# A change to a kernel

A Trainium2 kernel in Tile for eight cores. Each change is traced through the code before it is run; then its result is given, and at the end why.

## The inputs

From the reference program:

~~~python
D_MODEL = 1024
BATCH = 1
SEQ = 512
DEPTH = 2
HEAD_DIM = 64
BLK = 128
NEG = -1e30
RMS_EPS = 1e-6
FOX_HEADS = 8
DIL_HEADS = 8
DIL_BRANCHES = ((128, 1), (512, 4), (2048, 16))
MLA_HEADS = 8
MLA_Q_RANK = 384
MLA_KV_RANK = 256
MLA_NOPE = 64
MLA_ROPE = 32
MLA_V = 64
ROPE_THETA = 10000.0
SWA_Q_HEADS = 8
SWA_KV_HEADS = 2
SWA_WINDOW = 128
N_GROUPS = 4
EXPERTS_PER_GROUP = 8
N_EXPERTS = N_GROUPS * EXPERTS_PER_GROUP
EXPERT_TOPK = 2
D_EXPERT = 256
EVEN_SPLIT = [FOX_HEADS * HEAD_DIM] * 3 + [FOX_HEADS] + [DIL_HEADS * HEAD_DIM] * 3
EVEN_IN = sum(EVEN_SPLIT)
EVEN_MIX = (FOX_HEADS + DIL_HEADS) * HEAD_DIM
ODD_SPLIT = [MLA_Q_RANK, MLA_KV_RANK, MLA_ROPE, SWA_Q_HEADS * HEAD_DIM, SWA_KV_HEADS * HEAD_DIM, SWA_KV_HEADS * HEAD_DIM]
ODD_IN = sum(ODD_SPLIT)
ODD_MIX = MLA_HEADS * MLA_V + SWA_Q_HEADS * HEAD_DIM
N_EVEN = (DEPTH + 1) // 2
N_ODD = DEPTH // 2
kernel_name = "hybrid_fox_dilated_mla_swa_hmoe"
F32 = jnp.float32
~~~

The reference program's inputs, by name, type and shape, before any split over the cores:

~~~text
x: bfloat16 [1, 512, 1024]
attn_norm: bfloat16 [2, 1024]
ffn_norm: bfloat16 [2, 1024]
final_norm: bfloat16 [1024]
e_w_in: bfloat16 [1, 1024, 3080]
e_b_f: bfloat16 [1, 8]
e_w_out: bfloat16 [1, 1024, 1024]
o_w_in: bfloat16 [1, 1024, 1440]
o_q_norm: bfloat16 [1, 384]
o_kv_norm: bfloat16 [1, 256]
o_w_uq: bfloat16 [1, 384, 768]
o_w_ukv: bfloat16 [1, 256, 1024]
o_sinks: bfloat16 [1, 8]
o_w_out: bfloat16 [1, 1024, 1024]
moe_w_group: bfloat16 [2, 1024, 4]
moe_b_group: bfloat16 [2, 4]
moe_w_router: bfloat16 [2, 1024, 32]
moe_b_router: bfloat16 [2, 32]
moe_w_gate: bfloat16 [2, 4, 8, 1024, 256]
moe_w_up: bfloat16 [2, 4, 8, 1024, 256]
moe_w_down: bfloat16 [2, 4, 8, 256, 1024]
~~~

## The kernel

This version passes the check below. Parts that the changes do not touch are left out, as marked.

~~~python
import numpy as np
import ml_dtypes
import concourse.bass as bass
from concourse import mybir
BF = mybir.dt.bfloat16
HF = mybir.dt.float16
F32 = mybir.dt.float32
U32 = mybir.dt.uint32
ACTF = mybir.ActivationFunctionType
ALU = mybir.AluOpType
AX = mybir.AxisListType
ALL8 = ("core_a", "core_b", "hbm")
GROUPS = [list(range(8))]
P = 128
CAP = 64
NEG = -1e30
EPS = 1e-6
QSC = 96.0 ** -0.5
def input_shard_spec():
    return {
        "e_b_f": (None, ALL8),
        "o_sinks": (None, ALL8),
        "o_w_uq": (None, None, ALL8),
        "o_w_ukv": (None, None, ALL8),
        "moe_w_gate": (None, ("core_a", "core_b"), "hbm", None, None),
        "moe_w_up": (None, ("core_a", "core_b"), "hbm", None, None),
        "moe_w_down": (None, ("core_a", "core_b"), "hbm", None, None),
    }
# ... lines 29 to 65 left out
def _rope():
    inv = 10000.0 ** (-np.arange(0, 32, 2, dtype=np.float64) / 32)
    ang = np.arange(512)[:, None] * inv[None, :]
    return np.cos(ang), np.sin(ang)
def _f32_tables():
# ... lines 71 to 81 left out
    for n, a in cols.items():
        off[n] = (c, a.shape[1])
        c += a.shape[1]
        parts.append(np.asarray(a, np.float32))
    return np.concatenate(parts, 1).astype(np.float32), off
def _slope_rows():
    t = np.arange(512)
    r = np.zeros((8, 3, 512), np.float32)
    for h in range(8):
        s = 2.0 ** -(h + 1)
        r[h, 0] = s * (t // 256) * 256
        r[h, 1] = s * (t % 256)
    return r.astype(np.float16)
def kernel(tc, ins, outs):
    nc = tc.nc
# ... lines 97 to 106 left out
    pos_np = (2.0 ** -(np.arange(8) + 1))[:, None, None] * (np.arange(4)[None, None, :] * P + np.arange(P)[None, :, None])
    idb_d = nc.inline_tensor(np.eye(P).astype(ml_dtypes.bfloat16), name="identbt")
    pos_d = nc.inline_tensor(pos_np.astype(np.float32), name="slopepos")
    x = ins["x"]
    from contextlib import ExitStack
    with ExitStack() as st:
        cp = st.enter_context(tc.sbuf_pool(name="cp", bufs=1))
        wp = st.enter_context(tc.sbuf_pool(name="wp", bufs=1))
        bp = st.enter_context(tc.sbuf_pool(name="bp", bufs=3))
        ap = st.enter_context(tc.sbuf_pool(name="ap", bufs=1))
        kp = st.enter_context(tc.sbuf_pool(name="kp", bufs=2))
        sp = st.enter_context(tc.sbuf_pool(name="sp", bufs=2))
        pp = st.enter_context(tc.psum_pool(name="pp", bufs=7))
        wmp = st.enter_context(tc.psum_pool(name="wmp", bufs=1))
        ET = mybir.EngineType
        st.enter_context(tc.manual_schedule(engines={ET.SP, ET.PE}))
        def ps(shape, dt=F32, name="ps"):
            return pp.tile(shape, dt, name=name, tag="ps")
        def warm(n, rhs, w=None):
            wt = wmp.tile([P, 512], F32, name="warm", tag="warm")
            for _ in range(n):
                nc.tensor.matmul(wt[:], lhsT=(w or identh)[:], rhs=rhs, start=True, stop=True)
        gate_n = [0]
        def sp_gate(src):
            d = nc.dram_tensor("gate%d" % gate_n[0], [1, 1], src.dtype)
            gate_n[0] += 1
            nc.sync.dma_start(out=d[:, :], in_=src)
        def big(shape, dt, name):
            return bp.tile(shape, dt, name=name, tag="big")
        pre = cp.tile([P, 8], F32, name="pre")
        nc.vector.memset(pre[:], 0.0)
        nc.scalar.activation(pre[:, 4:8], pre[:, 0:4], ACTF.Exp)
        xt = big([P, 4, 1024], BF, "xt")
        for i in range(4):
            nc.sync.dma_start(out=xt[:, i, :], in_=x[0, i * P:(i + 1) * P, :])
        identb = cp.tile([P, P], BF, name="identb")
        nc.scalar.dma_start(out=identb[:], in_=idb_d[:, :])
        g0b = cp.tile([P, 8], BF, name="g0b")
        nc.scalar.dma_start(out=g0b[:], in_=ins["attn_norm"][0].rearrange("(k p) -> p k", p=P))
        g0 = cp.tile([P, 8], F32, name="g0")
        nc.gpsimd.tensor_copy(g0[:], g0b[:])
        identh = cp.tile([P, P], HF, name="identh")
        nc.gpsimd.tensor_copy(identh[:], identb[:])
        onesf = cp.tile([P, P], F32, name="onesf")
        nc.gpsimd.memset(onesf[:], 1.0)
        w0 = wp.tile([P, 8, 385], BF, name="w0", tag="w0")
        win = ins["e_w_in"][0]
        bfb = cp.tile([P, 1], BF, name="bfb")
        cb = cp.tile([P, cb_np.shape[1]], BF, name="cb")
        for c, base in ((6, 1536), (0, 0), (1, 1544), (2, 512), (3, 2056), (None, 0), (4, 1024), (5, 2568)):
            if c is None:
                nc.sync.dma_start(out=bfb[:], in_=ins["e_b_f"][0].partition_broadcast(P))
                nc.sync.dma_start(out=cb[:], in_=cb_d[:, :])
                continue
            if c == 6:
                src = win[:, bass.ds(pid + base, 1)]
                dst = w0[:, :, 384:385]
            else:
                src = win[:, bass.ds(pid * 64 + base, 64)]
                dst = w0[:, :, c * 64:(c + 1) * 64]
            nc.sync.dma_start(out=dst, in_=src.rearrange("(k p) c -> p k c", p=P))
        cf = cp.tile([P, cf_np.shape[1]], F32, name="cf")
        def C(n, a=0, b=None):
            o, w = cbo[n]
            return cb[:, o + a:o + (w if b is None else b)]
        def CF(n):
            o, w = cfo[n]
            return cf[:, o:o + w]
        ident = C("ident")
        xo = ap.tile([P, 512], BF, name="xo")
        for h in range(2):
            nc.sync.dma_start(out=xo[h * 64:(h + 1) * 64, :], in_=x[0, bass.ds(pid * 64, 64), h * 512:(h + 1) * 512])
        qa = [ap.tile([P, 512], HF, name="qa%d" % h) for h in range(2)]
        ka = [ap.tile([P, 512], HF, name="ka%d" % h) for h in range(2)]
        nc.vector.memset(qa[0][64:67, :], 16.0)
        nc.vector.memset(qa[1][64:67, :], 1.0)
        nc.sync.dma_start(out=ka[1][64:67, :], in_=slope_d[bass.ds(pid, 1), :, :].rearrange("a r t -> (a r) t"))
        wo_t = [wp.tile([P, 8, 1024], BF, name="wo%d" % l, tag="wo") for l in range(1)]
        def load_wo(wt, src):
            for hh in range(2):
                for half in range(2):
                    nc.sync.dma_start(
                        out=wt[half * 64:(half + 1) * 64, :, hh * 512:(hh + 1) * 512],
                        in_=src[half * 512:(half + 1) * 512, hh * 512:(hh + 1) * 512].rearrange("(r p) d -> p r d", p=64))
        load_wo(wo_t[0], ins["e_w_out"][0])
        def moe_small(l):
            wr_b = cp.tile([P, 8, 40], BF, name="wrb%d" % l)
            nc.gpsimd.memset(wr_b[:, :, 4:8], 0.0)
            nc.sync.dma_start(out=wr_b[:, :, 0:4], in_=ins["moe_w_group"][l].rearrange("(k p) c -> p k c", p=P))
            nc.sync.dma_start(out=wr_b[:, :, 8:40], in_=ins["moe_w_router"][l].rearrange("(k p) c -> p k c", p=P))
            gf = cp.tile([P, 8], BF, name="gf%d" % l)
            nc.sync.dma_start(out=gf[:], in_=ins["ffn_norm"][l].rearrange("(k p) -> p k", p=P))
            wr = cp.tile([P, 8, 40], F32, name="wr%d" % l)
            nc.gpsimd.tensor_tensor(out=wr[:], in0=wr_b[:], in1=gf[:].unsqueeze(2).to_broadcast([P, 8, 40]), op=ALU.mult)
            bb = cp.tile([64, 40], BF, name="bb%d" % l)
            nc.gpsimd.memset(bb[:, 4:8], -3e38)
            nc.sync.dma_start(out=bb[:, 0:4], in_=ins["moe_b_group"][l].partition_broadcast(64))
            nc.sync.dma_start(out=bb[:, 8:40], in_=ins["moe_b_router"][l].partition_broadcast(64))
            gf32 = cp.tile([P, 8], F32, name="gff%d" % l)
            nc.gpsimd.tensor_copy(gf32[:], gf[:])
            return wr, bb, gf32
        def gbc(src, name):
            g = cp.tile([P, 512], BF, name=name)
            for h in range(2):
                nc.sync.dma_start(out=g[h * 64:(h + 1) * 64, :], in_=src[h * 512:(h + 1) * 512].partition_broadcast(64))
            return g
        def expert_loads(l):
            res, up, down = [], [], []
            for e in range(4):
                t = [wp.tile([P, 8, 256], BF, name="wg%d_%d" % (l, e), tag="wg%d" % e),
                     wp.tile([P, 8, 256], BF, name="wu%d_%d" % (l, e), tag="wu%d" % e),
                     wp.tile([P, 2, 1024], BF, name="wd%d_%d" % (l, e), tag="wd%d" % e)]
                res.append(t)
                for n, dst, lst in (("moe_w_gate", t[0], up), ("moe_w_up", t[1], up), ("moe_w_down", t[2], down)):
                    lst.append(lambda n=n, dst=dst, e=e: nc.sync.dma_start(out=dst[:], in_=ins[n][l, 0, e].rearrange("(k p) f -> p k f", p=P)))
            return res, up, down
        ms = [moe_small(0)]
        nc.sync.dma_start(out=cf[:], in_=cf_d[:, :])
        iou = cp.tile([64, 32], U32, name="iou")
# ... lines 226 to 230 left out
        invn = cp.tile([P, 1], F32, name="invn")
        nc.gpsimd.memset(invn[0:64, :], 1.0 / 384)
        nc.gpsimd.memset(invn[64:128, :], 1.0 / 256)
        negh = cp.tile([P, 4], F32, name="negh")
        nc.gpsimd.memset(negh[:], -0.5)
        def pow_rsqrt(dst, src):
            nc.gpsimd.tensor_tensor(out=dst, in0=src, in1=negh[0:src.shape[0], 0:src.shape[-1]], op=ALU.pow)
        warm(4, identb[:].unsqueeze(1).to_broadcast([P, 4, P]), identb)
        hT = big([P, 8, 512], BF, "hT")
        w0h = big([P, 8, 385], HF, "w0h")
        ss = sp.tile([P, 4], F32, name="ss")
        rs = sp.tile([P, 4], F32, name="rs")
        def square(i, eng):
            junk = kp.tile([P, 1024], BF, name="junk")
            if eng:
                nc.scalar.activation(junk[:], xt[:, i, :], ACTF.Square, accum_out=ss[:, i:i + 1])
            else:
                nc.vector.scalar_tensor_tensor(out=junk[:], in0=xt[:, i, :], scalar=1.0, in1=xt[:, i, :], op0=ALU.mult, op1=ALU.mult, accum_out=ss[:, i:i + 1])
        def scale_w(c, w, eng):
            eng.tensor_tensor(out=w0h[:, :, c:c + w], in0=w0[:, :, c:c + w], in1=g0b[:].unsqueeze(2).to_broadcast([P, 8, w]), op=ALU.mult)
        for i2 in range(2):
            square(i2 * 2, 1)
            square(i2 * 2 + 1, 0 if i2 == 0 else 1)
            tps = []
            for k2 in range(4):
                t = ps([P, 2, 256], BF, "tp")
                for kk in range(2):
                    for i in range(2):
                        k = k2 * 2 + kk
                        nc.tensor.transpose(t[:, kk, i * P:(i + 1) * P], xt[:, i2 * 2 + i, k * P:(k + 1) * P], identb[:])
                dst = hT[:, k2 * 2:k2 * 2 + 2, i2 * 256:(i2 + 1) * 256]
                if k2 == 3:
                    nc.scalar.copy(dst, t[:])
                else:
                    nc.vector.tensor_copy(dst, t[:])
        scale_w(384, 1, nc.gpsimd)
        mm_ = sp.tile([P, 4], F32, name="mm_")
        nc.vector.tensor_scalar(out=mm_[:], in0=ss[:], scalar1=1.0 / 1024, scalar2=EPS, op0=ALU.mult, op1=ALU.add)
        pow_rsqrt(rs[:], mm_[:])
        for k in range(8):
            nc.vector.tensor_scalar_mul(w0h[:, k, 0:256], w0[:, k, 0:256], g0[:, k:k + 1])
        for k in range(8):
            if k % 2:
                nc.vector.tensor_scalar_mul(w0h[:, k, 256:384], w0[:, k, 256:384], g0[:, k:k + 1])
            else:
                nc.scalar.activation(w0h[:, k, 256:384], w0[:, k, 256:384], ACTF.Copy, scale=g0[:, k:k + 1])
        zp = ps([P, 4], F32, "zp")
        for i in range(4):
            for k in range(8):
                nc.tensor.matmul(zp[:, i:i + 1], lhsT=hT[:, k, i * P:(i + 1) * P], rhs=w0h[:, k, 384:385], start=k == 0, stop=k == 7)
        dg = ap.tile([P, 4, P], F32, name="dg", tag="hf")
        for i in range(4):
            nc.vector.tensor_scalar(out=dg[:, i, :], in0=identb[:], scalar1=rs[:, i:i + 1], scalar2=None, op0=ALU.mult)
        qkp = []
        for t in range(2):
            q = ps([P, 512], F32, "qk")
            for k in range(8):
                nc.tensor.matmul(q[:], lhsT=w0h[:, k, t * P:(t + 1) * P], rhs=hT[:, k, :], start=k == 0, stop=k == 7)
            qkp.append(q)
            if t == 0:
                rbp = ps([P, 512], F32, "rbp")
                nc.tensor.matmul(rbp[:], lhsT=onesf[:], rhs=dg[:].rearrange("p i t -> p (i t)"), start=True, stop=True)
                rbc = ap.tile([P, 512], F32, name="rbc", tag="G0")
                nc.vector.tensor_copy(rbc[:], rbp[:])
        for h in (1, 0):
            sl_ = slice(h * 64, (h + 1) * 64)
            nc.vector.scalar_tensor_tensor(out=qa[h][0:64, :], in0=qkp[0][sl_, :], scalar=0.125, in1=rbc[sl_, :], op0=ALU.mult, op1=ALU.mult)
            nc.vector.tensor_tensor(out=ka[h][0:64, :], in0=qkp[1][sl_, :], in1=rbc[sl_, :], op=ALU.mult)
        zt = sp.tile([P, 4], F32, name="zt")
        nc.vector.tensor_tensor(out=zt[:], in0=zp[:], in1=rs[:], op=ALU.mult)
        nc.vector.tensor_scalar(out=zt[:], in0=zt[:], scalar1=bfb[:], scalar2=None, op0=ALU.add)
        vt = ap.tile([P, 4, P], HF, name="vt")
        for i in range(4):
            v = ps([P, P], F32, "v")
            for k in range(8):
                nc.tensor.matmul(v[:], lhsT=hT[:, k, i * P:(i + 1) * P], rhs=w0h[:, k, 256:384], start=k == 0, stop=k == 7)
            nc.scalar.activation(vt[:, i, :], v[:], ACTF.Copy, scale=rs[:, i:i + 1])
        az = sp.tile([P, 4], F32, name="az")
        nc.vector.scalar_tensor_tensor(out=az[:], in0=zt[:], scalar=-1.0, in1=zt[:], op0=ALU.mult, op1=ALU.min)
        ez = sp.tile([P, 4], F32, name="ez")
        nc.scalar.activation(ez[:], az[:], ACTF.Exp)
        lz = sp.tile([P, 4], F32, name="lz")
        nc.scalar.activation(lz[:], ez[:], ACTF.Ln, bias=1.0)
        nc.scalar.activation(pre[:, 4:8], lz[:], ACTF.Exp)
        mz = sp.tile([P, 4], F32, name="mz")
        nc.vector.tensor_scalar(out=mz[:], in0=zt[:], scalar1=-1.0, scalar2=0.0, op0=ALU.mult, op1=ALU.max)
        nlf = sp.tile([P, 4], F32, name="nlf")
        nc.vector.tensor_add(nlf[:], mz[:], lz[:])
        def split3(dst, src, n):
            r1 = sp.tile([P, 4], F32, name="r1")
            r2 = sp.tile([P, 4], F32, name="r2")
            nc.vector.tensor_copy(dst[:, :, 0], src)
            nc.vector.tensor_sub(r1[:, :n], src, dst[:, :, 0])
            nc.vector.tensor_copy(dst[:, :, 1], r1[:, :n])
            nc.vector.tensor_sub(r2[:, :n], r1[:, :n], dst[:, :, 1])
            nc.vector.tensor_copy(dst[:, :, 2], r2[:, :n])
        l3 = sp.tile([P, 4, 3], BF, name="l3")
        split3(l3, nlf[:], 4)
        def attend_all(jobs, OT, eng_of, hooks):
            n_jobs = len(jobs)
            st_ = [dict() for _ in jobs]
            def stage_s(t):
                J = jobs[t]
                i, j0 = J["i"], J["j0"]
                n = (i + 1 - j0) * P
                S = ps([P, 512], F32, "S")
                nc.tensor.matmul(S[:, :n], lhsT=J["Q"][0:J["kd"], i * P:(i + 1) * P], rhs=J["K"][0:J["kd"], j0 * P:(i + 1) * P], start=True, stop=True)
                for (m, a, b) in J["masks"]:
                    nc.tensor.matmul(S[:, a:b], lhsT=ident, rhs=m, start=False, stop=True, skip_group_check=True)
                st_[t]["S"], st_[t]["n"] = S, n
            def stage_max(t):
                J, S, n = jobs[t], st_[t]["S"], st_[t]["n"]
                nm = ap.tile([P, 1], F32, name="nm", bufs=4)
                nc.vector.tensor_reduce(out=nm[:], in_=S[:, :n], axis=AX.X, op=ALU.max, negate=True)
                if J["sink"] is not None:
                    nm2 = ap.tile([P, 1], F32, name="nm2", bufs=4)
                    nc.vector.tensor_scalar(out=nm2[:], in0=nm[:], scalar1=J["sink"][1], scalar2=None, op0=ALU.min)
                    nm = nm2
                st_[t]["nm"] = nm
            def stage_exp(t):
                J, S, n, nm = jobs[t], st_[t]["S"], st_[t]["n"], st_[t]["nm"]
                pb = ap.tile([P, 512], HF, name="pb", bufs=4)
                den = ap.tile([P, 2], F32, name="den", bufs=4)
                nc.scalar.activation(pb[:, :n], S[:, :n], ACTF.Exp, bias=nm[:], accum_out=den[:, 0:1])
                if J["sink"] is not None:
                    nc.scalar.activation(den[:, 1:2], J["sink"][0], ACTF.Exp, bias=nm[:])
                st_[t]["pb"], st_[t]["den"] = pb, den
            def stage_norm(t):
                J, den = jobs[t], st_[t]["den"]
                if J["sink"] is not None:
                    nc.vector.tensor_scalar(out=den[:, 0:1], in0=den[:, 0:1], scalar1=den[:, 1:2], scalar2=None, op0=ALU.add)
                rc = ap.tile([P, 1], F32, name="rc", bufs=4)
                nc.vector.reciprocal(rc[:], den[:, 0:1])
                st_[t]["rc"] = rc
            def stage_t(t):
                J, n, pb = jobs[t], st_[t]["n"], st_[t]["pb"]
                pt = ps([P, 512], HF, "pt")
                for j in range(n // P):
                    nc.tensor.transpose(pt[:, j * P:(j + 1) * P], pb[:, j * P:(j + 1) * P], identh[:])
                st_[t]["pt"] = pt
            def stage_cp(t):
                n, pt = st_[t]["n"], st_[t]["pt"]
                pts = ap.tile([P, 512], HF, name="pts", bufs=3)
                if eng_of(t):
                    nc.scalar.copy(pts[:, :n], pt[:, :n])
                else:
                    nc.vector.tensor_copy(pts[:, :n], pt[:, :n])
                st_[t]["pts"] = pts
            def stage_pv(t):
                J, n, pts = jobs[t], st_[t]["n"], st_[t]["pts"]
                o = ps([P, 64], F32, "o")
                nb = n // P
                for j in range(nb):
                    nc.tensor.matmul(o[:], lhsT=pts[:, j * P:(j + 1) * P], rhs=J["v"](j + J["j0"]), start=j == 0, stop=j == nb - 1)
                h = J["half"] * 64
                nc.vector.tensor_scalar_mul(ob[:, J["i"], h:h + 64], o[:], st_[t]["rc"][:])
            def stage_out(t):
                J = jobs[t]
                if not J["last"]:
                    return
                i = J["i"]
                ot = ps([P, P], HF, "ot")
                nc.tensor.transpose(ot[:], ob[:, i, :], identh[:])
                nc.scalar.copy(OT[:, i * P:(i + 1) * P], ot[:])
            ob = ap.tile([P, 4, P], HF, name="ob")
            Q0 = jobs[0]["Q"][:, :] if jobs[0]["kd"] == P else identh[:].unsqueeze(1).to_broadcast([P, 4, P])
            with tc.manual_schedule(engines={ET.DVE, ET.Activation}):
                ok = lambda t: 0 <= t < n_jobs
                ok = lambda t: 0 <= t < n_jobs
                stage_s(0)
                for s_ in range(n_jobs + 4):
                    if ok(s_ + 1):
                        stage_s(s_ + 1)
                    if ok(s_):
                        stage_max(s_)
                        stage_exp(s_)
                    if ok(s_ - 2):
                        stage_norm(s_ - 2)
                        stage_t(s_ - 2)
                        stage_cp(s_ - 2)
                    if s_ in hooks:
                        hooks[s_]()
                    warm(1, Q0)
                    if ok(s_ - 3):
                        stage_pv(s_ - 3)
                    if ok(s_ - 4):
                        stage_out(s_ - 4)
        def a2a_o(OT):
            oall = ap.tile([P, 8, 64], HF, name="oall")
            with tc.collective(replica_groups=GROUPS, shared_outs=[oall[:]], sems=1) as cc:
                (r,) = cc.sems
                cc.remote_dma_broadcast_einops(oall[:], OT[:].rearrange("p (s u) -> p s u", s=8), remote_sem=r, rearrange="R p S u -> S p R u")
                cc.wait_inc(r, 16, acquire=[oall[:]])
            return oall
        def wout(oall, wt, res):
            y = ps([P, 512], F32, "wo")
            for r in range(8):
                for h in range(2):
                    nc.tensor.matmul(y[h * 64:(h + 1) * 64, :], lhsT=oall[:, r, :], rhs=wt[:, r, h * 512:(h + 1) * 512], start=r == 0, stop=r == 7)
            hn = ap.tile([P, 512], F32, name="hres", bufs=2)
            nc.vector.tensor_add(hn[:], y[:], res)
            return hn
        def rstd_of(h):
            junk = kp.tile([P, 512], BF, name="junk2", bufs=1)
            s1 = sp.tile([P, 1], F32, name="s1")
            nc.scalar.activation(junk[:], h[:], ACTF.Square, accum_out=s1[:])
            s2 = ps([P, 1], F32, "s2")
            nc.tensor.matmul(s2[:], lhsT=CF("pair"), rhs=s1[:], start=True, stop=True)
            m = sp.tile([P, 1], F32, name="m2")
            nc.vector.tensor_scalar(out=m[:], in0=s2[:], scalar1=1.0 / 1024, scalar2=EPS, op0=ALU.mult, op1=ALU.add)
            r = sp.tile([P, 1], F32, name="r2_")
            pow_rsqrt(r[:], m[:])
            return r
        def normed(h, g, dt, name):
            r = rstd_of(h)
            o = ap.tile([P, 512], dt, name=name)
            nc.vector.scalar_tensor_tensor(out=o[:], in0=h[:], scalar=r[:], in1=g[:], op0=ALU.mult, op1=ALU.mult)
            return o, r
        def moe_slots(l, hall, gat, gfn, pos, Y, ST, after_g):
            G0 = ap.tile([P, 4, 4, CAP], BF, name="G0")
            G = ap.tile([P, 4, 4, CAP], HF, name="G")
            GG = ap.tile([P, 4, 4, CAP], BF, name="GG")
            for j in range(4):
                nc.vector.tensor_tensor(out=G0[:, j], in0=C("iota1").unsqueeze(1).to_broadcast([P, 4, CAP]), in1=pos[:, j, :].unsqueeze(2).to_broadcast([P, 4, CAP]), op=ALU.is_equal)
                nc.scalar.activation(G[:, j], G0[:, j], ACTF.Copy, scale=gat[:, j, 4:5])
            for j in range(4):
                nc.gpsimd.tensor_tensor(out=GG[:, j], in0=G0[:, j], in1=gat[:, j, 0:4].unsqueeze(2).to_broadcast([P, 4, CAP]), op=ALU.mult)
            after_g()
            XT = ap.tile([P, 8, 4 * CAP], HF, name="XT")
# ... lines 460 to 468 left out
            aT = ap.tile([P, 2, 4, CAP], BF, name="aT")
            for ep in range(2):
# ... lines 471 to 479 left out
                th = kp.tile([P, 256], F32, name="th")
                gv = gp[:].rearrange("p m e s -> p (m e s)")
                nc.scalar.activation(th[:], gv, ACTF.Tanh, scale=0.5)
                a1 = kp.tile([P, 256], F32, name="a1")
# ... lines 484 to 502 left out
        def scatter(ST, Y, hh, j):
            sc = ps([P, 512], F32, "sc")
            for ep in range(2):
                nc.tensor.matmul(sc[:], lhsT=ST[:, ep, j * P:(j + 1) * P], rhs=Y[hh][:, ep, :], start=ep == 0, stop=ep == 1)
            return sc
        def moe(l, h1, after_hall, after_gat, after_rcv, n_warm=12):
            wr, bb, gfn = ms[l]
            hn = ap.tile([P, 512], BF, name="hn")
# ... lines 511 to 515 left out
            gat = ap.tile([P, 4, 5], F32, name="gat")
            gt = ap.tile([64, 8, 5], F32, name="gt")
# ... lines 518 to 521 left out
            hf = ap.tile([P, 4, P], F32, name="hf")
# ... lines 523 to 529 left out
            lg = sp.tile([64, 40], F32, name="lg")
            nc.vector.scalar_tensor_tensor(out=lg[:], in0=lp[:], scalar=r[0:64, :], in1=bb[:], op0=ALU.mult, op1=ALU.add)
            gm = sp.tile([64, 8], F32, name="gm")
            gi = sp.tile([64, 8], U32, name="gi")
            nc.vector.max_with_indices(gm[:], gi[:], lg[:, 0:8])
            ng = sp.tile([64, 4], F32, name="ng")
            nc.vector.tensor_tensor(out=ng[:], in0=iou[0:64, 0:4], in1=gi[:, 0:1].to_broadcast([64, 4]), op=ALU.not_equal)
            lm = sp.tile([64, 4], F32, name="lm")
            nc.vector.tensor_scalar(out=lm[:], in0=lg[:, 0:4], scalar1=gm[:, 0:1], scalar2=None, op0=ALU.subtract)
            me = sp.tile([64, 32], F32, name="me")
            nc.vector.scalar_tensor_tensor(out=me[:].rearrange("p (g e) -> p g e", g=4), in0=ng[:].unsqueeze(2).to_broadcast([64, 4, 8]), scalar=NEG,
                                           in1=lg[:, 8:40].rearrange("p (g e) -> p g e", g=4), op0=ALU.mult, op1=ALU.add)
            eg = sp.tile([64, 4], F32, name="eg")
            gs = sp.tile([64, 1], F32, name="gs")
            nc.scalar.activation(eg[:], lm[:], ACTF.Exp, accum_out=gs[:])
            ev = sp.tile([64, 8], F32, name="ev")
            ei = sp.tile([64, 8], U32, name="ei")
            nc.vector.max_with_indices(ev[:], ei[:], me[:])
            ee = sp.tile([64, 1], F32, name="ee")
            nc.scalar.activation(ee[:], ev[:, 0:1], ACTF.Exp, scale=-1.0, bias=ev[:, 1:2])
            oh = sp.tile([64, 2, 32], F32, name="oh")
            nc.vector.tensor_tensor(out=oh[:], in0=iou[0:64, :].unsqueeze(1).to_broadcast([64, 2, 32]), in1=ei[:, 0:2].unsqueeze(2).to_broadcast([64, 2, 32]), op=ALU.is_equal)
            dn = sp.tile([64, 1], F32, name="dn")
            nc.vector.scalar_tensor_tensor(out=dn[:], in0=ee[:], scalar=1.0, in1=gs[:], op0=ALU.add, op1=ALU.mult)
            t2 = sp.tile([64, 32], F32, name="t2")
            nc.vector.scalar_tensor_tensor(out=t2[:], in0=oh[:, 1, :], scalar=ee[:], in1=oh[:, 0, :], op0=ALU.mult, op1=ALU.add)
            rd = sp.tile([64, 1], F32, name="rd")
# ... lines 557 to 563 left out
            A = sp.tile([P, 4, 4], BF, name="A")
# ... lines 565 to 569 left out
            pos = sp.tile([P, 4, 4], HF, name="pos")
# ... lines 571 to 575 left out
            mxc = sp.tile([P, 1], F32, name="mxc")
            mxi = sp.tile([P, 1], mybir.dt.int32, name="mxi")
            def count():
                nc.vector.tensor_reduce(out=mxc[:], in_=cn_[:], axis=AX.X, op=ALU.max)
                nc.vector.tensor_copy(mxi[:], mxc[:])
            Y = [ap.tile([P, 2, 512], BF, name="Y", bufs=2) for _ in range(2)]
            ST = ap.tile([P, 2, 512], BF, name="ST")
            moe_slots(l, hall, gat, gfn, pos, Y, ST, count)
            load = nc.values_load(mxi[0:1, 0:1], min_val=0, max_val=512)
            rcv = [ap.tile([P, 2, 512], BF, name="rcv", bufs=4) for _ in range(4)]
            ysb = [ap.tile([P, 2, 512], BF, name="ysb", bufs=4) for _ in range(4)]
            def send(q):
                cc.remote_dma_broadcast_einops(rcv[q][:], ysb[q][:], remote_sem=cc.sems[q], rearrange="R (S p) j f -> S (R p) j f", sizes=dict(p=16))
            with tc.collective(replica_groups=GROUPS, shared_outs=[t[:] for t in rcv], sems=4) as cc:
                with tc.If(load > CAP, preferred_fallthrough_block=False) as br:
                    yx = big([P, 4, 1024], BF, "yx")
                    nc.vector.memset(yx[:], 0.0)
                    def add_round(Y, ST):
                        for hh in range(2):
                            for j in range(4):
                                sc = scatter(ST, Y, hh, j)
                                yv = yx[:, j, hh * 512:(hh + 1) * 512]
                                nc.vector.tensor_tensor(out=yv, in0=sc[:], in1=yv, op=ALU.add)
# ... lines 599 to 605 left out
                    for q in range(4):
                        hh, jp = q // 2, q % 2
                        nc.vector.tensor_copy(ysb[q][:], yx[:, jp * 2:jp * 2 + 2, hh * 512:(hh + 1) * 512])
                        send(q)
                with br.Else():
                    for q in range(4):
                        hh, jp = q // 2, q % 2
                        for jj in range(2):
                            sc = scatter(ST, Y, hh, jp * 2 + jj)
                            if jj:
                                nc.scalar.copy(ysb[q][:, jj, :], sc[:])
                            else:
                                nc.vector.tensor_copy(ysb[q][:, jj, :], sc[:])
                        send(q)
                for q in range(4):
                    cc.wait_inc(cc.sems[q], 16, acquire=[rcv[q][:]])
            after_rcv(rcv)
            warm(4, rcv[0][:, 0, :])
            y = ps([P, 512], F32, "ysum")
            for q in range(4):
                hh, jp = q // 2, q % 2
                for jj in range(2):
                    j = jp * 2 + jj
                    nc.tensor.matmul(y[hh * 64:(hh + 1) * 64, :], lhsT=C("sel", j * 64, j * 64 + 64), rhs=rcv[q][:, jj, :], start=j == 0, stop=j == 3)
            warm(6, rcv[0][:, 0, :])
            h2 = ap.tile([P, 512], F32, name="hres", bufs=2)
            nc.vector.tensor_add(h2[:], y[:], h1[:])
            return h2
        OT = ap.tile([P, 512], HF, name="OT")
        hk = {}
        def hook0():
            hk["cps"] = ps([P, 4, 3], F32, "cps")
            for i in range(4):
                for j in range(i + 1):
                    nc.tensor.matmul(hk["cps"][:, i, :], lhsT=C("tri") if j == i else C("ones"), rhs=l3[:, j, :], start=j == 0, stop=j == i)
        def hook1():
            cn = sp.tile([P, 4], F32, name="cn")
            nc.vector.tensor_reduce(out=cn[:], in_=hk["cps"][:], axis=AX.X, op=ALU.add)
            hk["c3"] = sp.tile([P, 4, 3], BF, name="c3")
            split3(hk["c3"], cn[:], 4)
        def hook2():
            ct = ps([3, 512], BF, "ct")
            for i in range(4):
                nc.tensor.transpose(ct[:, i * P:(i + 1) * P], hk["c3"][:, i, :], ident)
            nc.vector.tensor_scalar_mul(ka[0][64:67, :], ct[:], 1.0 / 16)
        jobs = []
        for i in (3, 2, 1, 0):
            n = (i + 1) * P
            jobs.append(dict(i=i, j0=0, Q=qa[1], K=ka[1], kd=67, v=lambda j: vt[:, j, 64:128], half=1, last=False, sink=None,
                             masks=[(C("thi", (3 - i) * P), 0, n), (C("tlo", (3 - i) * P), 0, n)]))
        for i in (3, 2, 1, 0):
            jobs.append(dict(i=i, j0=0, Q=qa[0], K=ka[0], kd=67, v=lambda j: vt[:, j, 0:64], half=0, last=True, sink=None,
                             masks=[(C("causal"), i * P, (i + 1) * P)]))
        attend_all(jobs, OT, lambda t: t % 3 == 2, {0: hook0, 1: hook1, 2: hook2})
        warm(5, OT[:])
        oall = a2a_o(OT)
        wo1 = wp.tile([P, 8, 1024], BF, name="wo1_", tag="wo")
        wl = wp.tile([P, 8, 672], BF, name="wl")
        owin = ins["o_w_in"][0]
        ws = wp.tile([P, 8, 192], BF, name="ws")
        def load_ws():
            kvo = nc.sync.snap(nc.sync.snap(pid // 4) * 64)
            for c, off in ((0, pid * 64 + 672), (1, kvo + 1184), (2, kvo + 1312)):
                nc.sync.dma_start(out=ws[:, :, c * 64:(c + 1) * 64], in_=owin[:, bass.ds(off, 64)].rearrange("(k p) c -> p k c", p=P))
        def load_wl():
            nc.sync.dma_start(out=wl[:], in_=owin[:, 0:672].rearrange("(k p) c -> p k c", p=P))
        qs = ap.tile([P, 512], HF, name="qs")
        ks = ap.tile([P, 512], HF, name="ks")
        nc.gpsimd.memset(qs[64:67, :], 1.0)
        nc.sync.dma_start(out=ks[64:67, :], in_=slope_d[bass.ds(pid, 1), :, :].rearrange("a r t -> (a r) t"))
        L1 = {}
        def load_small1():
            uq = cp.tile([P, 3, 96], BF, name="uq")
            nc.sync.dma_start(out=uq[:], in_=ins["o_w_uq"][0].rearrange("(k p) c -> p k c", p=P))
            qnb = cp.tile([P, 3], BF, name="qnb")
            nc.sync.dma_start(out=qnb[:], in_=ins["o_q_norm"][0].rearrange("(k p) -> p k", p=P))
            ukv = cp.tile([P, 2, P], BF, name="ukv")
            nc.sync.dma_start(out=ukv[:], in_=ins["o_w_ukv"][0].rearrange("(k p) c -> p k c", p=P))
            kvb = cp.tile([P, 2], BF, name="kvb")
            nc.sync.dma_start(out=kvb[:], in_=ins["o_kv_norm"][0].rearrange("(k p) -> p k", p=P))
            qn = cp.tile([P, 3], F32, name="qn")
            kvn = cp.tile([P, 2], F32, name="kvn")
            nc.gpsimd.tensor_copy(qn[:], qnb[:])
            nc.gpsimd.tensor_copy(kvn[:], kvb[:])
            wuq = cp.tile([P, 3, P], HF, name="wuq")
            wkv = cp.tile([P, 2, P], HF, name="wkv")
            for k in range(3):
                nc.gpsimd.tensor_scalar(out=wuq[:, k, 0:96], in0=uq[:, k, :], scalar1=qn[:, k:k + 1], scalar2=None, op0=ALU.mult)
                nc.gpsimd.tensor_scalar(out=wuq[:, k, 96:112], in0=uq[:, k, 80:96], scalar1=qn[:, k:k + 1], scalar2=-1.0, op0=ALU.mult, op1=ALU.mult)
                nc.gpsimd.tensor_scalar(out=wuq[:, k, 112:128], in0=uq[:, k, 64:80], scalar1=qn[:, k:k + 1], scalar2=None, op0=ALU.mult)
            for k in range(2):
                nc.gpsimd.tensor_scalar(out=wkv[:, k, :], in0=ukv[:, k, :], scalar1=kvn[:, k:k + 1], scalar2=None, op0=ALU.mult)
            rk = cp.tile([P, 64], F32, name="rk")
            nc.sync.dma_start(out=rk[64:128, :], in_=rk_d[bass.ds(pid * 64, 64), :])
            snk = cp.tile([P, 1], BF, name="snk")
            nc.sync.dma_start(out=snk[:], in_=ins["o_sinks"][0].partition_broadcast(P))
            spos = cp.tile([P, 4], F32, name="spos")
            nc.sync.dma_start(out=spos[:], in_=pos_d[bass.ds(pid, 1), :, :].rearrange("a p i -> (a p) i"))
            snkf = cp.tile([P, 2, 4], F32, name="snkf")
            nc.gpsimd.tensor_tensor(out=snkf[:, 0, :], in0=spos[:], in1=snk[:].to_broadcast([P, 4]), op=ALU.add)
            nc.gpsimd.tensor_scalar(out=snkf[:, 1, :], in0=snkf[:, 0, :], scalar1=-1.0, scalar2=None, op0=ALU.mult)
            ms.append(moe_small(1))
            g1 = gbc(ins["attn_norm"][1], "g1")
            gfin = gbc(ins["final_norm"], "gfin")
            L1.update(locals())
        sp_gate(oall[0:1, 0, 0:1])
        up0[4]()
        def g_gat0(t):
            sp_gate(t[0:1, 0, 0:1])
            for f in up0[5:] + down0:
                f()
            load_small1()
            load_ws()
        later = []
        def issue(n):
            for _ in range(n):
                later.pop(0)()
        def nothing(t):
            pass
        def g_rcv0(r):
            e1, up1, down1 = expert_loads(1)
            ew.append(e1)
            sp_gate(r[3][0:1, 0, 0:1])
            later.extend(up1 + down1)
            load_wl()
# ... lines 731 to 737 left out
        hbT = ap.tile([P, 4, P], HF, name="hbT")
# ... lines 739 to 752 left out
        ln = ap.tile([P, 384], HF, name="ln")
        sl = sp.tile([P, 2], F32, name="sl")
        nc.gpsimd.memset(sl[hi, 1:2], 0.0)
        jl = kp.tile([P, 512], BF, name="junk2", bufs=1)
        nc.scalar.activation(jl[:, 0:256], lat[:, 0:256], ACTF.Square, accum_out=sl[:, 0:1])
        nc.scalar.activation(jl[0:64, 256:384], lat[0:64, 256:384], ACTF.Square, accum_out=sl[0:64, 1:2])
        ra = sp.tile([P, 32], F32, name="ra")
        rb = sp.tile([P, 32], F32, name="rb")
# ... lines 761 to 766 left out
        ml = sp.tile([P, 1], F32, name="ml")
        nc.vector.scalar_tensor_tensor(out=ml[:], in0=sl[:, 0:1], scalar=sl[:, 1:2], in1=invn[:], op0=ALU.add, op1=ALU.mult)
        nc.vector.tensor_scalar(out=ml[:], in0=ml[:], scalar1=EPS, scalar2=None, op0=ALU.add)
        rl = sp.tile([P, 1], F32, name="rl")
# ... lines 771 to 777 left out
        lts = ap.tile([P, 384], HF, name="lts")
        nc.vector.tensor_copy(lts[:], lt[:].rearrange("p b u -> p (b u)"))
        la = ap.tile([P, 6, 512], HF, name="la")
# ... lines 781 to 788 left out
        def hTk(k):
            return hT4[:, (k % 4) * 2 + k // 4, :]
# ... lines 791 to 795 left out
        vv = ap.tile([P, 4, P], HF, name="vv", tag="vt")
# ... lines 797 to 801 left out
        OT1 = ap.tile([P, 512], HF, name="OT")
        qm = ap.tile([P, 512], HF, name="qm", tag="qa0")
        km = ap.tile([P, 512], HF, name="km", tag="ka0")
        jobs = []
# ... lines 806 to 812 left out
        def mla_q():
            pq = ps([P, 512], F32, "pq")
            for k in range(3):
                nc.tensor.matmul(pq[:], lhsT=wuq[:, k, :], rhs=la[:, 2 * k, :], start=k == 0, stop=k == 2)
            nc.vector.tensor_tensor(out=qm[:], in0=pq[:], in1=CF("ropeq"), op=ALU.mult)
        def mla_k():
            pk = ps([P, 512], F32, "pk")
            for k in range(2):
                nc.tensor.matmul(pk[0:64, :], lhsT=wkv[:, k, 0:64], rhs=la[:, 2 * k + 1, :], start=k == 0, stop=k == 1)
            nc.scalar.copy(km[0:64, :], pk[0:64, :])
            nc.gpsimd.tensor_copy(km[64:128, :], la[64:128, 5, :])
        def mla_v():
            v = ps([P, 4, 64], F32, "vs")
            for i in range(4):
                for k in range(2):
                    nc.tensor.matmul(v[:, i, :], lhsT=la[:, 2 * k + 1, i * P:(i + 1) * P], rhs=wkv[:, k, 64:128], start=k == 0, stop=k == 1)
            nc.scalar.copy(vv[:, :, 0:64], v[:])
# ... lines 830 to 835 left out
        def g_gat1(t):
            sp_gate(t[0:1, 0, 0:1])
            issue(len(later))
# ... lines 839 to 851 left out
~~~

## The check

Each version is built for the chip and then run in the instruction-level simulator with its race detector on. The run must end, and the outputs must be finite and agree with the reference within bounds. A version can fail by a data race, a semaphore race, a deadlock, NaN or inf, wrong values, a read of memory that it has not written, or a refusal by the build. The simulator fills memory that was never written with NaN and refuses most reads of bytes that still belong to an earlier tile. Tile gives a tile its slot at its first write; tiles of one tag take their slots in the order in which the code first writes them, while other ready work may be reordered; a deadlock over slots is found when the kernel is built. The race detector takes semaphore waits and drains, with what follows from them, as order. Queue order serves between TensorE's matmuls and transposes, except in the row-tile case below; on another engine it does not order a compute instruction's write after an earlier compute instruction's read, whatever the distance. It also counts as data races, when nothing orders them, two engines on one PSUM bank and 32-partition quadrant, reads included; two matmuls from different row tiles of one tiling mode into one bank and quadrant; and two Pool instructions in which different Q7 cores both read or both write the same 16 partitions, the cores being counted from each operand's start partition. A wait on an engine's compute instruction covers its earlier compute instructions. Most reads of SBUF or PSUM bytes last written under another tensor's name are refused, padding included.

## Change 1, to the kernel above

~~~diff
--- before.py
+++ after.py
@@ -135,25 +135,23 @@
             return bp.tile(shape, dt, name=name, tag="big")
         pre = cp.tile([P, 8], F32, name="pre")
         nc.vector.memset(pre[:], 0.0)
+        wz = cp.tile([P, P], HF, name="wz")
+        nc.vector.memset(wz[:], 0.0)
         nc.scalar.activation(pre[:, 4:8], pre[:, 0:4], ACTF.Exp)
         xt = big([P, 4, 1024], BF, "xt")
+        w0 = wp.tile([P, 8, 385], BF, name="w0", tag="w0")
+        win = ins["e_w_in"][0]
+        identb = cp.tile([P, P], BF, name="identb")
+        nc.scalar.dma_start(out=identb[:], in_=idb_d[:, :])
+        g0r = cp.tile([8, P], BF, name="g0r")
+        nc.scalar.dma_start(out=g0r[:], in_=ins["attn_norm"][0].rearrange("(k p) -> k p", p=P))
         for i in range(4):
             nc.sync.dma_start(out=xt[:, i, :], in_=x[0, i * P:(i + 1) * P, :])
-        identb = cp.tile([P, P], BF, name="identb")
-        nc.scalar.dma_start(out=identb[:], in_=idb_d[:, :])
-        g0b = cp.tile([P, 8], BF, name="g0b")
-        nc.scalar.dma_start(out=g0b[:], in_=ins["attn_norm"][0].rearrange("(k p) -> p k", p=P))
-        g0 = cp.tile([P, 8], F32, name="g0")
-        nc.gpsimd.tensor_copy(g0[:], g0b[:])
         identh = cp.tile([P, P], HF, name="identh")
         nc.gpsimd.tensor_copy(identh[:], identb[:])
-        onesf = cp.tile([P, P], F32, name="onesf")
-        nc.gpsimd.memset(onesf[:], 1.0)
-        w0 = wp.tile([P, 8, 385], BF, name="w0", tag="w0")
-        win = ins["e_w_in"][0]
         bfb = cp.tile([P, 1], BF, name="bfb")
         cb = cp.tile([P, cb_np.shape[1]], BF, name="cb")
-        for c, base in ((6, 1536), (0, 0), (1, 1544), (2, 512), (3, 2056), (None, 0), (4, 1024), (5, 2568)):
+        for c, base in ((0, 0), (1, 1544), (2, 512), (3, 2056), (6, 1536), (None, 0), (4, 1024), (5, 2568)):
             if c is None:
                 nc.sync.dma_start(out=bfb[:], in_=ins["e_b_f"][0].partition_broadcast(P))
                 nc.sync.dma_start(out=cb[:], in_=cb_d[:, :])
@@ -235,87 +233,13 @@
         nc.gpsimd.memset(negh[:], -0.5)
         def pow_rsqrt(dst, src):
             nc.gpsimd.tensor_tensor(out=dst, in0=src, in1=negh[0:src.shape[0], 0:src.shape[-1]], op=ALU.pow)
-        warm(4, identb[:].unsqueeze(1).to_broadcast([P, 4, P]), identb)
-        hT = big([P, 8, 512], BF, "hT")
-        w0h = big([P, 8, 385], HF, "w0h")
+        warm(9, wz[:].unsqueeze(1).to_broadcast([P, 4, P]), wz)
+        hT = big([P, 8, 512], HF, "hT")
+        g0 = cp.tile([P, 8], F32, name="g0")
         ss = sp.tile([P, 4], F32, name="ss")
         rs = sp.tile([P, 4], F32, name="rs")
-        def square(i, eng):
-            junk = kp.tile([P, 1024], BF, name="junk")
-            if eng:
-                nc.scalar.activation(junk[:], xt[:, i, :], ACTF.Square, accum_out=ss[:, i:i + 1])
-            else:
-                nc.vector.scalar_tensor_tensor(out=junk[:], in0=xt[:, i, :], scalar=1.0, in1=xt[:, i, :], op0=ALU.mult, op1=ALU.mult, accum_out=ss[:, i:i + 1])
-        def scale_w(c, w, eng):
-            eng.tensor_tensor(out=w0h[:, :, c:c + w], in0=w0[:, :, c:c + w], in1=g0b[:].unsqueeze(2).to_broadcast([P, 8, w]), op=ALU.mult)
-        for i2 in range(2):
-            square(i2 * 2, 1)
-            square(i2 * 2 + 1, 0 if i2 == 0 else 1)
-            tps = []
-            for k2 in range(4):
-                t = ps([P, 2, 256], BF, "tp")
-                for kk in range(2):
-                    for i in range(2):
-                        k = k2 * 2 + kk
-                        nc.tensor.transpose(t[:, kk, i * P:(i + 1) * P], xt[:, i2 * 2 + i, k * P:(k + 1) * P], identb[:])
-                dst = hT[:, k2 * 2:k2 * 2 + 2, i2 * 256:(i2 + 1) * 256]
-                if k2 == 3:
-                    nc.scalar.copy(dst, t[:])
-                else:
-                    nc.vector.tensor_copy(dst, t[:])
-        scale_w(384, 1, nc.gpsimd)
-        mm_ = sp.tile([P, 4], F32, name="mm_")
-        nc.vector.tensor_scalar(out=mm_[:], in0=ss[:], scalar1=1.0 / 1024, scalar2=EPS, op0=ALU.mult, op1=ALU.add)
-        pow_rsqrt(rs[:], mm_[:])
-        for k in range(8):
-            nc.vector.tensor_scalar_mul(w0h[:, k, 0:256], w0[:, k, 0:256], g0[:, k:k + 1])
-        for k in range(8):
-            if k % 2:
-                nc.vector.tensor_scalar_mul(w0h[:, k, 256:384], w0[:, k, 256:384], g0[:, k:k + 1])
-            else:
-                nc.scalar.activation(w0h[:, k, 256:384], w0[:, k, 256:384], ACTF.Copy, scale=g0[:, k:k + 1])
-        zp = ps([P, 4], F32, "zp")
-        for i in range(4):
-            for k in range(8):
-                nc.tensor.matmul(zp[:, i:i + 1], lhsT=hT[:, k, i * P:(i + 1) * P], rhs=w0h[:, k, 384:385], start=k == 0, stop=k == 7)
-        dg = ap.tile([P, 4, P], F32, name="dg", tag="hf")
-        for i in range(4):
-            nc.vector.tensor_scalar(out=dg[:, i, :], in0=identb[:], scalar1=rs[:, i:i + 1], scalar2=None, op0=ALU.mult)
-        qkp = []
-        for t in range(2):
-            q = ps([P, 512], F32, "qk")
-            for k in range(8):
-                nc.tensor.matmul(q[:], lhsT=w0h[:, k, t * P:(t + 1) * P], rhs=hT[:, k, :], start=k == 0, stop=k == 7)
-            qkp.append(q)
-            if t == 0:
-                rbp = ps([P, 512], F32, "rbp")
-                nc.tensor.matmul(rbp[:], lhsT=onesf[:], rhs=dg[:].rearrange("p i t -> p (i t)"), start=True, stop=True)
-                rbc = ap.tile([P, 512], F32, name="rbc", tag="G0")
-                nc.vector.tensor_copy(rbc[:], rbp[:])
-        for h in (1, 0):
-            sl_ = slice(h * 64, (h + 1) * 64)
-            nc.vector.scalar_tensor_tensor(out=qa[h][0:64, :], in0=qkp[0][sl_, :], scalar=0.125, in1=rbc[sl_, :], op0=ALU.mult, op1=ALU.mult)
-            nc.vector.tensor_tensor(out=ka[h][0:64, :], in0=qkp[1][sl_, :], in1=rbc[sl_, :], op=ALU.mult)
-        zt = sp.tile([P, 4], F32, name="zt")
-        nc.vector.tensor_tensor(out=zt[:], in0=zp[:], in1=rs[:], op=ALU.mult)
-        nc.vector.tensor_scalar(out=zt[:], in0=zt[:], scalar1=bfb[:], scalar2=None, op0=ALU.add)
+        l3 = sp.tile([P, 4, 3], BF, name="l3")
         vt = ap.tile([P, 4, P], HF, name="vt")
-        for i in range(4):
-            v = ps([P, P], F32, "v")
-            for k in range(8):
-                nc.tensor.matmul(v[:], lhsT=hT[:, k, i * P:(i + 1) * P], rhs=w0h[:, k, 256:384], start=k == 0, stop=k == 7)
-            nc.scalar.activation(vt[:, i, :], v[:], ACTF.Copy, scale=rs[:, i:i + 1])
-        az = sp.tile([P, 4], F32, name="az")
-        nc.vector.scalar_tensor_tensor(out=az[:], in0=zt[:], scalar=-1.0, in1=zt[:], op0=ALU.mult, op1=ALU.min)
-        ez = sp.tile([P, 4], F32, name="ez")
-        nc.scalar.activation(ez[:], az[:], ACTF.Exp)
-        lz = sp.tile([P, 4], F32, name="lz")
-        nc.scalar.activation(lz[:], ez[:], ACTF.Ln, bias=1.0)
-        nc.scalar.activation(pre[:, 4:8], lz[:], ACTF.Exp)
-        mz = sp.tile([P, 4], F32, name="mz")
-        nc.vector.tensor_scalar(out=mz[:], in0=zt[:], scalar1=-1.0, scalar2=0.0, op0=ALU.mult, op1=ALU.max)
-        nlf = sp.tile([P, 4], F32, name="nlf")
-        nc.vector.tensor_add(nlf[:], mz[:], lz[:])
         def split3(dst, src, n):
             r1 = sp.tile([P, 4], F32, name="r1")
             r2 = sp.tile([P, 4], F32, name="r2")
@@ -324,8 +248,86 @@
             nc.vector.tensor_copy(dst[:, :, 1], r1[:, :n])
             nc.vector.tensor_sub(r2[:, :n], r1[:, :n], dst[:, :, 1])
             nc.vector.tensor_copy(dst[:, :, 2], r2[:, :n])
-        l3 = sp.tile([P, 4, 3], BF, name="l3")
-        split3(l3, nlf[:], 4)
+        def square(i, eng):
+            junk = kp.tile([P, 1024], BF, name="junk")
+            if eng:
+                nc.scalar.activation(junk[:], xt[:, i, :], ACTF.Square, accum_out=ss[:, i:i + 1])
+            else:
+                nc.vector.scalar_tensor_tensor(out=junk[:], in0=xt[:, i, :], scalar=1.0, in1=xt[:, i, :], op0=ALU.mult, op1=ALU.mult, accum_out=ss[:, i:i + 1])
+        def transposes(i2, on_act):
+            for k2 in range(4):
+                t = ps([P, 2, 256], BF, "tp")
+                for kk in range(2):
+                    k = k2 * 2 + kk
+                    for i in range(2):
+                        nc.tensor.transpose(t[:, kk, i * P:(i + 1) * P], xt[:, i2 * 2 + i, k * P:(k + 1) * P], identb[:])
+                    dst = hT[:, k, i2 * 256:(i2 + 1) * 256]
+                    if k in on_act:
+                        nc.scalar.activation(dst, t[:, kk, :], ACTF.Copy, scale=g0[:, k:k + 1])
+                    else:
+                        nc.vector.tensor_scalar_mul(dst, t[:, kk, :], g0[:, k:k + 1])
+        def proj(t):
+            q = ps([P, 512], F32, "qk")
+            for k in range(8):
+                nc.tensor.matmul(q[:], lhsT=w0[:, k, t * P:(t + 1) * P], rhs=hT[:, k, :], start=k == 0, stop=k == 7)
+            return q
+        def evac_q(h):
+            sl_ = slice(h * 64, (h + 1) * 64)
+            nc.vector.scalar_tensor_tensor(out=qa[h][0:64, :], in0=qp[sl_, :], scalar=0.125, in1=rbc[sl_, :], op0=ALU.mult, op1=ALU.mult)
+        def evac_k(h):
+            sl_ = slice(h * 64, (h + 1) * 64)
+            nc.vector.tensor_tensor(out=ka[h][0:64, :], in0=kpj[sl_, :], in1=rbc[sl_, :], op=ALU.mult)
+        def v_proj(i):
+            v = ps([P, P], F32, "v")
+            for k in range(8):
+                nc.tensor.matmul(v[:], lhsT=hT[:, k, i * P:(i + 1) * P], rhs=w0[:, k, 256:384], start=k == 0, stop=k == 7)
+            nc.scalar.activation(vt[:, i, :], v[:], ACTF.Copy, scale=rs[:, i:i + 1])
+        with tc.manual_schedule(engines={ET.DVE, ET.Activation}):
+            gp_ = ps([P, 8], BF, "gp_")
+            nc.tensor.transpose(gp_[:], g0r[:], identb[0:8, 0:8])
+            nc.vector.tensor_copy(g0[:], gp_[:])
+            square(0, 1)
+            square(1, 0)
+            transposes(0, (3, 7))
+            square(2, 1)
+            square(3, 1)
+            transposes(1, (6, 7))
+            mm_ = sp.tile([P, 4], F32, name="mm_")
+            nc.vector.tensor_scalar(out=mm_[:], in0=ss[:], scalar1=1.0 / 1024, scalar2=EPS, op0=ALU.mult, op1=ALU.add)
+            pow_rsqrt(rs[:], mm_[:])
+            rh = sp.tile([P, 2, 4], BF, name="rh")
+            nc.vector.tensor_copy(rh[:, 0, :], rs[:])
+            nc.vector.tensor_sub(rh[:, 1, :], rs[:], rh[:, 0, :])
+            qp = proj(0)
+            rbp = ps([P, 512], F32, "rbp")
+            for i in range(4):
+                for t in range(2):
+                    nc.tensor.matmul(rbp[:, i * P:(i + 1) * P], lhsT=rh[:, t, i:i + 1].to_broadcast([P, P]), rhs=identb[:], start=t == 0, stop=t == 1)
+            rbc = ap.tile([P, 512], F32, name="rbc", tag="G0")
+            nc.scalar.copy(rbc[:], rbp[:])
+            evac_q(1)
+            kpj = proj(1)
+            evac_k(1)
+            zp = ps([P, 4], F32, "zp")
+            for i in range(4):
+                for k in range(8):
+                    nc.tensor.matmul(zp[:, i:i + 1], lhsT=hT[:, k, i * P:(i + 1) * P], rhs=w0[:, k, 384:385], start=k == 0, stop=k == 7)
+            zt = sp.tile([P, 4], F32, name="zt")
+            nc.vector.tensor_tensor(out=zt[:], in0=zp[:], in1=rs[:], op=ALU.mult)
+            nc.vector.tensor_scalar(out=zt[:], in0=zt[:], scalar1=bfb[:], scalar2=None, op0=ALU.add)
+            az = sp.tile([P, 4], F32, name="az")
+            nc.vector.scalar_tensor_tensor(out=az[:], in0=zt[:], scalar=-1.0, in1=zt[:], op0=ALU.mult, op1=ALU.min)
+            ez = sp.tile([P, 4], F32, name="ez")
+            nc.scalar.activation(ez[:], az[:], ACTF.Exp)
+            lz = sp.tile([P, 4], F32, name="lz")
+            nc.scalar.activation(lz[:], ez[:], ACTF.Ln, bias=1.0)
+            mz = sp.tile([P, 4], F32, name="mz")
+            nc.vector.tensor_scalar(out=mz[:], in0=zt[:], scalar1=-1.0, scalar2=0.0, op0=ALU.mult, op1=ALU.max)
+            nc.scalar.activation(pre[:, 4:8], lz[:], ACTF.Exp)
+        def fox_gate():
+            nlf = sp.tile([P, 4], F32, name="nlf")
+            nc.vector.tensor_add(nlf[:], mz[:], lz[:])
+            split3(l3, nlf[:], 4)
         def attend_all(jobs, OT, eng_of, hooks):
             n_jobs = len(jobs)
             st_ = [dict() for _ in jobs]
@@ -399,7 +401,7 @@
                 ok = lambda t: 0 <= t < n_jobs
                 stage_s(0)
                 for s_ in range(n_jobs + 4):
-                    if ok(s_ + 1):
+                    if s_ + 1 < n_jobs:
                         stage_s(s_ + 1)
                     if ok(s_):
                         stage_max(s_)
@@ -656,7 +658,16 @@
         for i in (3, 2, 1, 0):
             jobs.append(dict(i=i, j0=0, Q=qa[0], K=ka[0], kd=67, v=lambda j: vt[:, j, 0:64], half=0, last=True, sink=None,
                              masks=[(C("causal"), i * P, (i + 1) * P)]))
-        attend_all(jobs, OT, lambda t: t % 3 == 2, {0: hook0, 1: hook1, 2: hook2})
+        def step0():
+            for i in range(4):
+                v_proj(i)
+            evac_q(0)
+            fox_gate()
+        def step1():
+            hook0()
+            evac_k(0)
+            hook1()
+        attend_all(jobs, OT, lambda t: t % 3 == 2, {0: step0, 1: step1, 2: hook2})
         warm(5, OT[:])
         oall = a2a_o(OT)
         wo1 = wp.tile([P, 8, 1024], BF, name="wo1_", tag="wo")
~~~

### Trace

1. Hunks in order.
 - Hunk 1: adds `wz` (cp, [P,128] HF, DVE memset). Replaces `g0b` [P,8] by `g0r` [8,P], loaded on the ACT queue. Drops `onesf`. Moves `w0`, and puts column 384 fifth in the load order.
 - Hunk 2: `warm(9, ..., wz)`. `hT` becomes HF and `w0h` (tag big) goes. `g0` is now to be written by DVE. The old projection code is removed.
 - Hunk 3: a manual DVE/ACT block with tiles `gp_`, 8 × `tp`, `qp`, `rbp`, `kpj`, `zp` of PSUM tag `ps` (7 slots), plus `rh` (sp). `fox_gate` is deferred.
 - Hunk 4: `ok(s_ + 1)` becomes `s_ + 1 < n_jobs`.
 - Hunk 5: `step0` and `step1` become hooks 0 and 1.

2. `wz` is fully written by `nc.vector.memset(wz[:], 0.0)` before the nine warm matmuls. Operands are HF [128,128] and a broadcast [P,4,P], and the output is one bank of `wmp`. No DMA is needed first. This closes on the memset line.

3. Gain path. `g0r` is filled whole by `rearrange("(k p) -> k p", p=P)`, so row k holds gains k*128..k*128+127. `nc.tensor.transpose(gp_[:], g0r[:], identb[0:8, 0:8])` has K=8 and M=128, and its output is [128,8] BF, matching the input dtype. The Trainium skill's PSUM page says 2-byte transposes write aligned pairs; 8 elements with unit step give four whole words. `gp_` is alone in its bank. DVE then copies it to `g0` F32, giving g0[p,k] = gain[k*128+p], the layout the old code had.

4. `transposes(0, (3, 7))`. For k2=0, PE writes t[:,0,0:256], DVE evacuates k=0, PE writes t[:,1,...], DVE evacuates k=1. For k2=1, k=2 goes to DVE and k=3 to ACT, both reading one bank. For k2=3, k=6 goes to DVE and k=7 to ACT. In the second call only k2=3 uses ACT, for both halves.
 Question: can DVE reading half 0 overlap PE writing half 1, or ACT reading half 1, in the same bank and quadrants? That would be a bank conflict even though the bytes are disjoint. Tile's bank tracker serializes any same-bank pair of two engines within a tensor, and each `t` is one tensor, so semaphores order transpose kk=0, read kk=0, transpose kk=1, read kk=1. Manual scheduling fixes issue order only; dependencies are still traced. The resulting waits run forward in program order on each engine, so no cycle arises.

5. Does the second half's transpose harm the first half? It clears has_written bits, not data, and nothing accumulates in `tp`. Each output has 128 elements, starting at a multiple of 256 bytes. Evacuations write HF to SBUF with scalar `g0[:, k:k+1]` F32 in SBUF, legal on DVE and on ACT. Over both calls, k=0..7 and columns 0..255 and 256..511 cover all of `hT`.

6. Projections. `lhsT=w0` BF with `rhs=hT` HF mixes two 2-byte dtypes. The unchanged `wout` multiplies HF `oall` by BF `wt`, so the builder accepts that pair. The gain has moved from the weights to the activations, and the sum over k,p of w·(g·x) is the same product. Every `w0` column is loaded: six blocks 0..383 and column 384 by c=6. Reordering the loads changes only time, since the reads wait for the DMAs.

7. `rbp`. For i=0..3 and t=0,1: `lhsT=rh[:, t, i:i+1].to_broadcast([P, P])`, `rhs=identb[:]`. Output[m,n] = Σ_k rh[k,t,i]·I[k,n] = rh[n,t,i] on every m, so t=0 plus t=1 gives the BF head plus BF remainder of rs, about 16 bits of mantissa. `start=t == 0` clears the bits of the whole bank for i=1, but group i=0 has already ended and its data remains. The groups are never open together. A stationary step of 0 lies inside the column-step range the skill's TensorE page gives. `rh` is written whole by the copy and the subtract. ACT copies `rbp` to `rbc`; DVE reads `rbc` afterwards through a tracked dependency.

8. Statistics. `ss` columns 0,2,3 come from ACT and column 1 from DVE, all before `mm_`. `pow_rsqrt` on Pool writes `rs`, and DVE then waits for it in program order. Pool's inputs (`negh`, `mm_`) do not depend on later DVE work, so no cycle. `junk` has two slots; square 2 waits for square 0 and square 3 for square 1, both earlier.

9. PSUM slots, taking the stricter rotation of 7. Indices: gp_ 0, tp 1–8, qp 9, rbp 10, kpj 11, zp 12, S0 13, S1 14, v0–v3 15–18, S2 19, cps 20. v1 (16) needs qp (9), whose last reader `evac_q(0)` comes later in the text than v1..v3. Does PE wait for something DVE cannot reach? DVE's order is `stage_max(0)`, `evac_q(0)`, `fox_gate`; the first needs S0, already issued, and the second needs qp and `rbc`. DVE reaches it and v1 proceeds.
 v3 (18) needs kpj (11), last read by `evac_k(0)` in `step1`. Before that, DVE runs `fox_gate` (needs `lz`, done by ACT in the first block) and `stage_max(1)`, which needs S1 (14), issued on PE before v0. `evac_k(0)` itself precedes `hook1` and does not need cps. DVE therefore gets there without v3. With a free list the live set is qp, kpj, S0, S1 plus up to three v tiles, which also moves.

10. ACT in that window runs `exp(0)`, four v evacuations, `exp(1)`. v3's evacuation waits for PE, which waits for DVE's `evac_k(0)`, which needs nothing from `exp(1)`. S3 (21) needs S1 (14), released by `exp(1)`, after v3. cps (20) needs S0, released by `exp(0)`. ct (23) needs v1 (16). No cycle.

11. Use order. Jobs 0–3 need `qa[1]`, `ka[1]`, written by `evac_q(1)` and `evac_k(1)` in the block, with rows 64:67 from the memset and the slope DMA. `stage_s(4)`, at s_=3, needs `qa[0]` (step0), `ka[0][0:64]` (step1) and `ka[0][64:67]` (hook2, s_=2): all traced earlier. `stage_pv(0)`, at s_=3, needs `vt`, written at step0. `hook0` reads `l3`, written by `fox_gate` in step0; `hook1` reads cps after `hook0`. `rbc` (tag G0) keeps its slot until `evac_k(0)`, long before `G0` of the first moe.

12. Names. `mz` and `lz` are kernel-scope variables assigned before `fox_gate` runs; likewise `qp`, `kpj`, `rbc`. No printed line outside the removed ones uses `onesf`, `g0b`, `w0h` or `dg`; moe, moe_slots and other lines are partly left out, so only printed uses can be judged. `cp` gains 512 B per partition and loses 512 B plus `g0b`; `rh` is tiny. In hunk 4, s_ starts at 0, so the two conditions are equal.

13. Weighing. Arithmetic is preserved, slots move under either allocation order, and every read has an earlier writer. The riskiest new access is DVE, ACT and PE touching one `tp` bank by halves, closed by same-tensor bank serialization under `dst = hT[:, k, i2 * 256:(i2 + 1) * 256]`. The next is the long life of `qp` and `kpj`, closed by DVE reaching `evac_q(0)` and `evac_k(0)` without v1 or v3. The forecast is a pass.

Verdict before the run: it passes the check (chance of passing: 84 in 100).

### Result

The version passed the check.

## Why change 1 passed

A near version read memory that it had not written, or went out of bounds:

~~~text
concourse.bass_interp.WorkerFailure: Worker process crashed during simulation: 1 (exit code 1), 2 (exit code 1), 3 (exit code 1), 4 (exit code 1), 5 (exit code 1), 6 (exit code 1), 7 (exit code 1), 8 (exit code 1)
Worker 1 raised RuntimeError: Attempt to read data for sbuf tensor ka0_156 (id: 19) accessed memory that's partially uninitialized
(The other workers' errors are in this exception's `raised`, and on stderr.)
~~~

From that version to this one:

~~~diff
--- before.py
+++ after.py
@@ -667,7 +667,6 @@
             hook0()
             evac_k(0)
-        def step2():
             hook1()
-        attend_all(jobs, OT, lambda t: t % 3 == 2, {0: step0, 1: step1, 2: step2, 3: hook2})
+        attend_all(jobs, OT, lambda t: t % 3 == 2, {0: step0, 1: step1, 2: hook2})
         warm(5, OT[:])
         oall = a2a_o(OT)
~~~

The place where the near version broke is the order in which `ka[0]` is filled. In `attend_all`, each trip calls `stage_s(s_ + 1)` before `hooks[s_]()`. Job 4 is the first with `K=ka[0]`, so `stage_s(4)` is written in trip s_=3 and reads rows 0:67 (`kd=67`). Whatever it reads that a hook writes must come from hooks 0 to 2.

In this version `step0` at 0 writes rows 0:64 of `qa[0]` through `evac_q(0)`; its rows 64:67 come from an early memset. `step1` at 1 writes rows 0:64 of `ka[0]` through `evac_k(0)` and runs `hook1`, which makes `c3`. `hook2` at 2 writes `ka[0][64:67, :]`. The line that keeps this is `{0: step0, 1: step1, 2: hook2}`.

The near version put `hook1` in a `step2` at 2 and `hook2` at 3. In trip 3 its `stage_s(4)` stood ahead of the write of rows 64:67. Tile derives dependencies from the order in which the code accesses a tile, so a read written before the write does not wait for it. The message names `ka0_156` as "partially uninitialized". The reader is the score matmul of job 4: in the printed code only `stage_s` of jobs 4 to 7 reads `ka[0]`, and `stage_s(5)` comes in trip 4, after `hook2`. The tile is only partly unwritten because rows 0:64 were already written by `evac_k(0)`. The deciding rule comes from the loop code and the message.

On a chip. No chip run of this version is shown, and a pass in the simulator leaves that open.

The trace in hindsight. Step 11 decided it: "`stage_s(4)`, at s_=3, needs" rows 64:67 from "hook2, s_=2". The recount agrees, and the near version's run confirms that one hook later is too late. Step 13 ranked the shared `tp` bank and the long life of `qp` and `kpj` as riskiest, while the near failure came from the order in step 11. The slot indices of step 9 (v1 16 on qp 9, v3 18 on kpj 11) also recount. The pass settles, for the simulator, the mixed HF and BF operands of step 6, which rested on `wout`, and the removed names of step 12, which rested partly on left-out lines.

To carry over. When operand writes are moved into hooks of a software-pipelined loop, compare each hook's trip with the trip in which the prefetched stage first reads those rows, counting that the prefetch is written before the hook of the same trip.
